# A change to a kernel

A Trainium2 kernel in raw Bass. Each change is traced through the code before it is run; then its result is given, and at the end why.

## The inputs

From the reference program:

~~~python
D_MODEL = 1024
BATCH = 1
SEQ = 1024
DEPTH = 1
MIX_WIDTH = D_MODEL
ATT_WIDTH = MIX_WIDTH // 2
POOL_WIDTH = MIX_WIDTH - ATT_WIDTH
HEAD_DIM = 64
N_Q_HEADS = ATT_WIDTH // HEAD_DIM
N_KV_HEADS = 2
Q_PER_KV = N_Q_HEADS // N_KV_HEADS
KV_WIDTH = N_KV_HEADS * HEAD_DIM
Q_BLOCK = 128
GRID_W = 64
AXIS_ROPE_DIM = HEAD_DIM // 2
ROPE_THETA = 10000.0
POOL_WINDOWS = (2, 4, 8, 16)
N_POOL_GROUPS = len(POOL_WINDOWS)
POOL_GROUP_DIM = POOL_WIDTH // N_POOL_GROUPS
IN_PROJ_WIDTH = ATT_WIDTH + 2 * KV_WIDTH + POOL_WIDTH
D_FF = 2816
CONV_W = 3
N_MOD = 6
EPS = 1e-6
CTX_LEN = 256
W_CONV = 512
W_FNO = 512
N_FGROUPS = 4
N_HEADS = 8
W_ATTN = N_HEADS * HEAD_DIM
WIN_H = 8
WIN_W = 16
Q_BLOCK_W = 16
K_BLOCK_W = 2 * WIN_W
N_BRANCH = 3
NEG_INF = -1e30
D_IN = 4 * W_CONV + 2 * W_FNO + 4 * W_ATTN + N_BRANCH * D_MODEL
KV_LO = 4 * W_CONV + 2 * W_FNO + W_ATTN
KV_HI = KV_LO + 2 * W_ATTN
_drawn_inputs = setup_inputs
def setup_inputs(seed=0):
    out = dict(first_inputs(seed))
    for name, value in second_inputs(seed + 1).items():
        if name != "x":
            out[name + "_2"] = value
    return out
def setup_inputs(seed=0):
    import zlib
    import numpy as np
    out = dict(_drawn_inputs(seed))
    spreads = {}
    factors = {'b_ada': 5.099,
     'norm1_g': 8.0,
     'q_norm_g': 8.0,
     'k_norm_g': 8.0,
     'pool_scale': 2.876,
     'norm2_g': 8.0,
     'conv_b': 8.0,
     'ctx_2': 6.136,
     'c_ctx_2': 2.859,
     'norm_g_2': 3.98,
     'b_ada_2': 8.0,
     'b_in_2': 8.0,
     'b_conv_2': 64.0,
     'rpb_2': 200.0}
    for name, (base, spread) in spreads.items():
        noise = np.random.default_rng([zlib.crc32(name.encode()), seed]).standard_normal(out[name].shape)
        drawn = base * np.exp(spread * noise) if base else spread * noise
        out[name] = __import__('jax').numpy.asarray(drawn.astype(out[name].dtype))
    for name, factor in factors.items():
        out[name] = (out[name] * factor).astype(out[name].dtype)
    return out
~~~

## The kernel

This version passes the check below. Parts that the changes do not touch are left out, as marked.

~~~python
import math
from contextlib import ExitStack, contextmanager
import numpy as np
import concourse.bass as bass
from concourse import mybir
F32 = mybir.dt.float32
F32R = mybir.dt.float32r
ACT = mybir.ActivationFunctionType
ALU = mybir.AluOpType
AX = mybir.AxisListType
P = 128
D = 1024
T = 1024
KD = D // P
TT = T // P
HALF = 512
# ... lines 17 to 26 left out
KH, KW, QW = 8, 32, 16
NLOC = 12 * KW
NB = GRID // QW
# ... lines 30 to 32 left out
KCS = [min(max(n * QW - 8, 0), GRID - KW) for n in range(NB)]
# ... lines 34 to 49 left out
IN_ORDER = ("k", "p0", "q0", "p1", "m0", "q1", "p2", "m1", "q2", "p3", "m2", "q3", "m3", "v")
MIX_AT = [IN_ORDER.index(f"m{g}") for g in range(4)]
POOL_AT = [IN_ORDER.index(f"p{g}") for g in range(4)]
TURN_AT = [IN_ORDER.index(name) for name in ("k", "q0", "q1", "q2", "q3")]
# ... lines 54 to 59 stand in the diff
_n = N_OUT1 + KD
for _g in GROUPS:
    N_UP.append(_n)
    N_DOWN.append(_n + 2 * _g)
# ... lines 64 to 66 left out
N_GF = N_F + 8
N_GC = N_GF + 16
N_A = N_GC + 16
N_GA = N_A + 16
# ... lines 71 to 77 stand in the diff
    NVEC += _w
_CONSTS = [("ident", 128), ("headmean", 128), ("rot", 128), ("headsel", 2), ("one", 1), ("eps", 1), ("zero", 1), ("edge", 64)]
CCOL, NCONST = {}, 0
for _name, _w in _CONSTS:
    CCOL[_name] = NCONST
    NCONST += _w
class Steps:
    def __init__(self, eng, sem):
        self.eng, self.sem, self.done, self.before = eng, sem, 0, 0
    def did(self, ins):
        ins.then_inc(self.sem, 1)
        self.done += 1
    def settle(self):
        self.eng.wait_ge(self.sem, self.before + self.done)
    @contextmanager
    def loop(self, count, each):
        first = self.done
# ... lines 95 to 97 left out
        assert self.done - first == each, (self.done - first, each)
        self.before, self.done = 0, first + count * each
def build(nc, A, out):
    ctx = ExitStack()
    with ctx:
        BASE = 16512
        def at(name, kb, shape, dt=F32):
            return nc.alloc_sbuf_tensor_at(name, shape, dt, offset=BASE + int(kb * 1024))
        def sem(name):
            return ctx.enter_context(nc.semaphore(name))
# ... lines 108 to 116 left out
        SQ = [at(f"SQ{s}", 64 + 4 * s, [P, T]) for s in range(2)]
# ... lines 118 to 121 left out
        C1B = at("C1B", 80, [P, D])
# ... lines 123 to 126 left out
        ADA1 = [at(f"ADA1{j}", 96 + 16 * j, [P, 4, D]) for j in range(4)]
        C1A = at("C1A", 188, [P, D])
        SQS = at("SQS", 72, [P, T])
        SQ1 = at("SQ1", 64, [P, KD, T])
        ADA2 = [at(f"ADA2{s}", kb, [P, 2, D]) for s, kb in enumerate((8, 152))]
        C2B = [at(f"C2B{v}", 120 + 4 * v, [P, D]) for v in range(2)]
# ... lines 133 to 171 left out
        S = at("S", 0, [P, KD, T])
# ... lines 173 to 176 left out
        ADA5 = at("ADA5", 108, [P, PER_CHUNK, D])
        JUNK = at("JUNK", 144, [P, D])
        C1D = at("C1D", 148, [P, D])
        C2D = [at(f"C2D{v}", 152 + 4 * v, [P, D]) for v in range(2)]
        ADA4 = [at(f"ADA4{s}", 32 + 16 * s, [P, 4, D]) for s in range(2)]
# ... lines 182 to 190 left out
        small = 200 + 1.5625 + 1.8125
        MOD1 = at("MOD1", small, [P, 48])
        MOD2 = at("MOD2", small + 0.1875, [P, 24, 2])
        A1 = at("A1", small + 0.375, [P, KD])
        A2 = at("A2", small + 0.40625, [P, KD])
        A3 = at("A3", small + 0.4375, [P, KD, 2])
        SD = at("SD", small + 0.59375, [P, TT])
        RS = at("RS", small + 0.625, [P, TT])
        QSD = at("QSD", small + 0.65625, [P, TT, NQ])
        RSN = at("RSN", small + 1.15625, [P, TT, NQ])
        NIL = at("NIL", small + 0.5625, [P, 1])
        RC2 = at("RC2", small + 0.5, [P, 2])
        SD2 = at("SD2", small + 0.53125, [P, 2])
        MX = at("MX", small + 1.40625, [P, 8])
        NBI = at("NBI", small + 1.4375, [P, 8])
        SUM = at("SUM", small + 1.46875, [P, 8])
# ... lines 207 to 212 stand in the diff
        def con(name, w, j=0):
            return CON[:, CCOL[name] + j:CCOL[name] + j + w]
        ident, one, eps, zero = con("ident", P), con("one", 1), con("eps", 1), con("zero", 1)
        acc = ctx.enter_context(nc.psum_tensor("acc", [P, 2, T], F32))
        turn = ctx.enter_context(nc.psum_tensor("turn", [P, T], F32))
        bank6 = ctx.enter_context(nc.psum_tensor("bank6", [P, HALF], F32))
        bank7 = ctx.enter_context(nc.psum_tensor("bank7", [P, HALF], F32))
        turns = [turn[:, 0:HALF], turn[:, HALF:], bank7[:, :]]
        consts_in, x_in, rope_in = sem("consts_in"), [sem(f"x_in{k}") for k in range(KD)], sem("rope_in")
        cond_in, cond_ready = sem("cond_in"), sem("cond_ready")
        ada1_in = [sem(f"ada1_in{k}") for k in range(KD)]
        ada2_in = [sem("ada2_in0"), sem("ada2_in1")]
        ada4_in, ada5_in = [sem("ada4_in0"), sem("ada4_in1")], sem("ada5_in")
        ada_used = sem("ada_used")
# ... lines 227 to 229 left out
        act_step, dve_step, pool_step = sem("act_step"), sem("dve_step"), sem("pool_step")
        sq_ready, sq_used = sem("sq_ready"), sem("sq_used")
        sd_ready, rs_ready, rb_done = sem("sd_ready"), sem("rs_ready"), sem("rb_done")
# ... lines 233 to 239 stand in the diff
        mixh_ready = sem("mixh_ready")
        kst_act, kst_dve = sem("kst_act"), sem("kst_dve")
        vt_done, vh_ready, vl_ready = sem("vt_done"), sem("vh_ready"), sem("vl_ready")
# ... lines 243 to 276 left out
        def _(sp):
            def load_w(n, slot, name, index, k, first=False):
                if not first:
# ... lines 280 to 284 left out
            sp.dma_start(VEC[:, :], A["vecs"]).then_inc(consts_in, 16)
            sp.dma_start(CON[:, :], A["consts"]).then_inc(consts_in, 16)
            sp.dma_start(C1A[:, :], A["conds"][0]).then_inc(cond_in, 16)
# ... lines 288 to 290 left out
            for k in range(KD):
                if k == 1:
                    for _ in range(2):
                        load_w(w8, w8, "w8", w8, KD, first=True)
                        w8 += 1
                sp.dma_start(ADA1[k // 2][:, 2 * (k % 2):2 * (k % 2) + 2, :], A["ada"][2 * k:2 * k + 2].rearrange("a p i -> p a i")
                             ).then_inc(ada1_in[k], 16)
# ... lines 298 to 300 left out
            sp.wait_ge(mods_ready, 2)
            sp.dma_start(COS[:, :], A["rope"][0]).then_inc(rope_in, 16)
            sp.dma_start(SIN[:, :], A["rope"][1]).then_inc(rope_in, 16)
            sp.wait_ge(mods_ready, 4)
            for v in range(2):
                sp.dma_start(C2B[v][:, :], A["conds"][1 + v]).then_inc(cond_in, 16)
            def load_ada2(h):
                if h >= 2:
                    sp.wait_ge(ada_used, 16 + 2 * h - 2)
                sp.dma_start(ADA2[h % 2][:, :, :], A["ada"][48 + 2 * h:50 + 2 * h].rearrange("a p i -> p a i")
# ... lines 311 to 313 left out
            sp.wait_ge(mods_ready, KD)
# ... lines 315 to 327 left out
            def load_ada4(j):
                if j >= 2:
                    sp.wait_ge(ada_used, 28 + 4 * (j - 1))
                i = ADA_LATE[4 * j]
                sp.dma_start(ADA4[j % 2][:, :, :], A["ada"][i:i + 4].rearrange("a p i -> p a i")).then_inc(ada4_in[j % 2], 16)
# ... lines 333 to 344 left out
            for g, gk in enumerate(GROUPS):
                for s in range(2):
                    load_w(N_UP[g] + s, s, "w8", w8 + s, KD)
                if g == 0:
# ... lines 349 to 351 left out
                    for c in range(4):
                        if c > 0:
                            for n in range(2, 6) if c == 1 else range(2 * c + 2, 2 * c + 4):
                                load_w(n + N_UP[0], n % 2, "w8", n + w8, KD)
                            sp.wait_ge(ada_used, 52 + PER_CHUNK * c)
# ... lines 357 to 368 left out
                name, first = ("w8", w8) if gk == KD else ("w6", 0)
# ... lines 370 to 434 left out
        def _(pool):
            steps = Steps(pool, pool_step)
            def split_w(n, slot, k, first=False):
                pool.wait_ge(w_in[slot], (n - slot) * 8 + 16)
                if not first:
                    pool.wait_ge(acc_done, n - 1)
                f, h = WF[slot][:, :, :].rearrange("p k n -> p (k n)"), WH[slot][:, :, :].rearrange("p k n -> p (k n)")
                pool.tensor_tensor(h[:, 0:FEW], f[:, 0:FEW], zero.to_broadcast([P, FEW]), ALU.add).then_inc(w_hi, 1)
                pool.tensor_scalar(h[:, FEW:k * P], f[:, FEW:k * P], 1.0, 1.0, ALU.mult, ALU.mult).then_inc(w_hi, 1)
# ... lines 444 to 446 left out
            pool.wait_ge(consts_in, 32)
            for n in range(N_OUT1 + 1):
                split_w(n, n % 2, 1 if n in MIXES else KD, first=n < 2)
            def stack_queries(it, s, step, done=None):
                if step == 0:
                    pool.wait_ge(qh_ready, it * 2 + (s + 1))
                    steps.did(pool.tensor_tensor(QL[:, :, :], QN[:, :, span(it * 256 + 128 * s)], QH[:, :, :].bitcast(F32),
                                                 ALU.subtract))
                else:
                    b = step - 1
                    steps.settle()
# ... lines 458 to 460 left out
                    pool.tensor_tensor(dst, QL[64 * b:64 * b + 64, :, :],
                                       zero[64 * b:64 * b + 64, :].unsqueeze(2).to_broadcast([HD, 4, P]), ALU.add
                                       ).then_inc(qst_pool, 1)
                    pool.wait_ge(qst_pool, it * 4 + (2 * s + b + 1))
            def normalise(it, u):
                pool.wait_ge(rc_ready, it * 16 + (u + 1))
                x, r = EX[u % 4], RC[:, u % 4:u % 4 + 1]
                pool.tensor_tensor(x[:, 0:FEW], x[:, 0:FEW], r.to_broadcast([P, FEW]), ALU.mult).then_inc(exn_ready, 1)
                pool.tensor_scalar(x[:, FEW:], x[:, FEW:], r, 1.0, ALU.mult, ALU.mult).then_inc(exn_ready, 1)
# ... lines 470 to 484 left out
            pool.tensor_tensor(NIL[:, :], zero, zero, ALU.add).then_inc(ml_ready, 1)
# ... lines 486 to 490 left out
            with steps.loop(3, 2) as it:
# ... lines 492 to 503 left out
            def normalise2(u0, u):
                pool.wait_ge(rc_ready, u0 + (64 + u + 1))
                x, r = EX2[u % 4], RC[:, u % 2:u % 2 + 1]
                pool.tensor_tensor(x[:, 0:FEW], x[:, 0:FEW], r.to_broadcast([P, FEW]), ALU.mult).then_inc(exn2_ready, 1)
                pool.tensor_scalar(x[:, FEW:], x[:, FEW:], r, 1.0, ALU.mult, ALU.mult).then_inc(exn2_ready, 1)
# ... lines 509 to 525 left out
        def _(pe):
            def context_gemm(context, slot, k_n=KD):
                for k in range(k_n):
                    for w, x in ((WH, HCH), (WH, HCL), (WL, HCH)):
# ... lines 530 to 535 stand in the diff
                    pe.wait_ge(acc_read, n)
                if context is not None:
                    context_gemm(context, 0)
                def products(k, s, w, x):
# ... lines 540 to 543 left out
                for k in range(KD - 1):
                    pe.wait_ge(hh_ready, q * KD + k + 1)
                    for s in range(2):
                        products(k, s, WH, HH)
                        products(k, s, WL, HH)
# ... lines 549 to 554 stand in the diff
                    products(KD - 1, s, WH, HH)
                    products(KD - 1, s, WL, HH)
                    products(KD - 1, s, WH, HL).then_inc(acc_done, 1)
            def halves_pair(n, q, context=None):
# ... lines 559 to 625 left out
            def stats(q, sums, h=None):
                pe.wait_ge(sq_summed, norm_step(q, h))
                for t in token_tiles(h):
                    mm = pe.matmul(bank6[:, t:t + 1], sums[:, P * t:P * t + P], one, start=True, stop=True)
# ... lines 630 to 635 left out
            pe.wait_ge(consts_in, 32)
            stats(0, SQ1[:, 0, :])
            spread_rs(0)
            def rotate(m):
# ... lines 640 to 643 left out
                else:
                    for t in range(TT):
                        mm = pe.matmul(bank6[:, 64 + t * NQ + 2 * (m - 1):64 + t * NQ + 2 * m],
                                       CV[n % 2][:, P * t:P * t + P], con("headsel", 2), start=True, stop=True)
                    mm.then_inc(qstat_done, 1)
                if m > 0:
                    pe.wait_ge(post_done, TURN_AT[m - 1] + 1)
                for c in range(2):
# ... lines 652 to 657 stand in the diff
                mm = pe.matmul(turn[:, HALF * c:HALF * c + HALF], con("headmean", P), CV[0][:, HALF * c:HALF * c + HALF],
                               start=True, stop=True)
            mm.then_inc(kms_done, 1)
            for n in range(2, N_OUT1 - 1):
# ... lines 662 to 708 left out
            def attend(it, last):
                def values(q, b):
# ... lines 711 to 713 left out
                    for k in range(TT):
                        if k % 4 == 0:
                            pe.wait_ge(ptl_ready, now + (2 + k // 4 + 1))
                        for x in (PTH, PTL):
                            mm = pe.matmul(bank6[:, P * c:P * c + 2 * P], VTOK[:, k, b % 2, :], x[:, k, c:c + 2, :],
# ... lines 719 to 739 left out
            pe.matmul(bank6[0:1, 0:1], one, one, start=True, stop=True).then_inc(pv_done, 2)
# ... lines 741 to 948 left out
            def channels(it):
# ... lines 950 to 955 left out
                pe.matmul(bank6[0:1, 0:P], FE[:, QT:QT + 1], COS_C, start=True, stop=True)
                pe.matmul(bank6[:, P:P + 1], COS_C, ALT[:, 2:3], start=True, stop=True).then_inc(chan_done, 1)
            def tokens(it):
                pe.wait_ge(vw_ready, it * 2 + 2)
                for i, bank in enumerate((bank7, bank7, bank6, bank6)):
# ... lines 961 to 994 left out
        def _(act):
            steps = Steps(act, act_step)
# ... lines 997 to 1006 left out
            def root(q, h=None):
                tiles = slice(0, TT) if h is None else slice(4 * h, 4 * h + 4)
                act.wait_ge(stat_done, norm_step(q, h))
                act.activation(SD[:, tiles], bank6[:, tiles], ACT.Sqrt, bias=eps, scale=1.0 / D).then_inc(sd_ready, 1)
# ... lines 1011 to 1023 left out
                            root(q, 1)
            act.wait_ge(cond_in, 16)
            act.activation(C1A[:, :], C1A[:, :], ACT.Silu).then_inc(cond_ready, 1)
            for k in range(KD):
# ... lines 1028 to 1033 stand in the diff
            for v in range(2):
                act.activation(C2B[v][:, :], C2B[v][:, :], ACT.Silu).then_inc(cond_ready, 1)
            modulate(0, lambda k: MOD1[:, k:k + 1], range(6, KD))
            def pool_first(g):
# ... lines 1038 to 1044 left out
            for n in range(N_OUT1 - 1):
# ... lines 1046 to 1050 left out
                if n == MIX_AT[3]:
                    act.activation(MH[:, KD - 1, :], src, ACT.Copy, scale=vec("pool_scale", 3)).then_inc(mixh_ready, 1)
                elif n in POOLS:
                    act.activation(EV[slot][:, :], src, ACT.Copy).then_inc(acc_read, 1)
                elif n in MIXES:
                    g = MIXES[n]
                    act.activation(EV[slot][:, :], src, ACT.Copy, scale=vec("pool_scale", g)).then_inc(acc_read, 1)
                    act.wait_ge(acc_read, n + 1)
                    act.activation(MH[:, 4 + g, :], EV[slot][:, :], ACT.Copy).then_inc(mixh_ready, 1)
                else:
# ... lines 1061 to 1063 left out
                    steps.did(act.activation(CV[slot][:, :], src, ACT.Square))
                    act.activation(EV[slot][:, :], src, ACT.Copy, scale=vec("k_norm_g" if n == 0 else "q_norm_g")
                                   ).then_inc(acc_read, 1)
                    act.wait_ge(acc_read, n + 1)
                    steps.settle()
# ... lines 1069 to 1075 left out
            act.activation(QSD[:, :, :], bank6[:, 64:64 + TT * NQ].rearrange("p (t h) -> p t h", h=NQ), ACT.Sqrt, bias=eps,
# ... lines 1077 to 1117 left out
            def other_parts(it, b):
                act.wait_ge(pv_done, it * 8 + (2 * b + 4))
                act.wait_ge(o_ready, it * 4 + (b + 1))
                act.activation(OTMP[0:64, :], bank6[64:128, :], ACT.Copy).then_inc(otmp_ready, 1)
# ... lines 1122 to 1129 left out
            act.activation(C1B[:, :], C1B[:, :], ACT.Silu).then_inc(cond_ready, 1)
# ... lines 1131 to 1156 left out
            for c in (C1D, *C2D):
                act.activation(c[:, :], c[:, :], ACT.Silu).then_inc(cond_ready, 1)
            def gated_chunk(g, it):
# ... lines 1160 to 1170 left out
                act.activation(EV[0][:, :], CV[0][:, :], ACT.Silu).then_inc(silu_done, 1)
                act.wait_ge(gated, it * 3 + (3 * f0 + 3))
                act.activation(GH[:, block_of(it), :], CV[0][:, :], ACT.Copy).then_inc(gh_ready, 1)
            for g, gk in enumerate(GROUPS):
# ... lines 1175 to 1178 left out
                if g == 2:
                    act.wait_ge(cstat_done, 1)
                    act.activation(SD2[:, :], bank6[:, 16:18], ACT.Sqrt, bias=eps, scale=1.0 / D).then_inc(csd_ready, 1)
# ... lines 1182 to 1199 left out
            def queries(p, src):
                for half in range(2):
                    dst = Q2[:, HALF * half:HALF * half + HALF].rearrange("p (n r c) -> p n r c", n=NB, c=QW)
                    ins = act.activation(dst, src[:, HALF * half:HALF * half + HALF].rearrange("p (r n c) -> p n r c", n=NB, c=QW),
                                         ACT.Identity, bias=column_at(BQ8, p), scale=-SCALE)
                ins.then_inc(acc_read, 1)
            def context_values(p, src):
                act.activation(VT2[:, NB * HALF:], src[:, 0:CTX], ACT.Identity, bias=b_in(p + 32)).then_inc(c2_read, 1)
            def local_values(p, src):
                v = src.rearrange("p (r c) -> p r c", c=GRID)
                for b in range(NB):
                    dst = VT2[:, HALF * b:HALF * b + HALF].rearrange("p (r c) -> p r c", c=KW)
                    ins = act.activation(dst, v[:, :, KCS[b]:KCS[b] + KW], ACT.Identity, bias=b_in(p + 32))
                ins.then_inc(acc_read, 1)
            def branch_gate(p, src):
                act.activation(CBF[:, block_of(p), :], src, ACT.Silu, bias=b_in(p + 36)).then_inc(acc_read, 1)
# ... lines 1216 to 1229 left out
            def turned_first(it, u):
# ... lines 1231 to 1233 left out
                act.activation(PT2[u % 2][:, 0:HALF], bank6[:, :], ACT.Copy).then_inc(pt2_ready, 1)
# ... lines 1235 to 1326 left out
            def channels(it):
# ... lines 1328 to 1330 left out
                act.activation(ALT[:, 3:4], bank6[:, P:P + 1], ACT.Copy).then_inc(vw_ready, 1)
            def tokens(it):
                act.wait_ge(seq_done, it + 1)
                act.activation(SB[:, :], bank6[:, :], ACT.Copy).then_inc(sb_ready, 1)
                act.wait_ge(y_ready, it * 2 + 3)
                act.activation(BRH[:, block_of(it), :], CV[1][:, :], ACT.Copy).then_inc(brh_ready, 1)
            def project(it):
# ... lines 1338 to 1347 left out
                act.activation(EV[1][:, :], acc[:, 1, :], ACT.Silu, bias=b_in(it + 20)).then_inc(acc_read, 1)
# ... lines 1349 to 1365 left out
            with act.Fori(0, 4) as it:
                n = it * 4 + N_A
                for j, (s, b0, fn) in enumerate(((0, 0, ACT.Identity), (1, 8, ACT.Identity), (0, 4, ACT.Identity),
                                                 (1, 12, ACT.Silu))):
# ... lines 1370 to 1378 left out
        def _(dve):
            steps = Steps(dve, dve_step)
            def link(ins):
                steps.did(ins)
                steps.settle()
# ... lines 1384 to 1387 left out
            def normed_chunk(q, k, scale):
                if k >= 3:
                    dve.wait_ge(hl_ready, q * KD + k - 2)
                dve.scalar_tensor_tensor(out=XN[k % 3][:, :], in0=XT[:, k, :], scalar=scale, in1=turn[:, :],
                                         op0=ALU.mult, op1=ALU.mult).then_inc(xn_ready, 1)
            def normed_second(q, k, shift):
                dve.wait_ge(hh_ready, q * KD + k + 1)
                dve.scalar_tensor_tensor(out=HL[:, k, :], in0=XN[k % 3][:, :], scalar=shift, in1=HH[:, k, :].bitcast(F32),
                                         op0=ALU.add, op1=ALU.subtract).then_inc(hl_ready, 1)
            def add_half(q, h, gate, stream):
                x = stream[:, KD - 1, HALVES[h]]
                dve.scalar_tensor_tensor(out=x, in0=acc[:, 1, HALVES[h]], scalar=gate(KD - 1), in1=x, op0=ALU.mult, op1=ALU.add
                                         ).then_inc(half_added, 1)
            def sum_half(q, h):
                dve.wait_ge(half_squared, 2 * (q - 1) + h + 1)
                dve.tensor_tensor(SQS[:, HALVES[h]], SQS[:, HALVES[h]], turn[:, HALVES[h]], ALU.add).then_inc(sq_summed, 1)
# ... lines 1404 to 1409 left out
            def normed_by_halves(q, n, gate, scale, shift):
                def first(h, k):
                    if k >= 3:
                        dve.wait_ge(hl_ready, chunk_base(q) + h * KD + k - 2)
                    dve.scalar_tensor_tensor(out=XN[k % 3][:, HALVES[h]], in0=XT[:, k, HALVES[h]], scalar=scale(k),
                                             in1=turn[:, HALVES[h]], op0=ALU.mult, op1=ALU.mult).then_inc(xn_ready, 1)
                def second(h, k):
                    dve.wait_ge(hh_ready, chunk_base(q) + h * KD + k + 1)
                    dve.scalar_tensor_tensor(out=HL[:, k, HALVES[h]], in0=XN[k % 3][:, HALVES[h]], scalar=shift(k),
                                             in1=HH[:, k, HALVES[h]].bitcast(F32), op0=ALU.add, op1=ALU.subtract
                                             ).then_inc(hl_ready, 1)
                for h in range(2):
                    dve.wait_ge(rb_done, norm_step(q, h))
                    for k in range(KD):
                        first(h, k)
                        if h == 0 and k == 0:
                            second_half(q, n, gate, XT)
                        if k > 0:
                            second(h, k - 1)
                        if h == 0 and k == 1:
                            sum_half(q, 1)
# ... lines 1431 to 1439 stand in the diff
                if k < KD - 1:
# ... lines 1441 to 1449 stand in the diff
            invert(0)
            first_products(1)
            for k in range(KD):
# ... lines 1453 to 1462 stand in the diff
                normed_chunk(0, k, A1[:, k:k + 1])
                if k > 0:
                    normed_second(0, k - 1, MOD1[:, k - 1:k])
            normed_second(0, KD - 1, MOD1[:, KD - 1:KD])
            dve.wait_ge(rope_in, 32)
            for b in (UP, *WINS):
                steps.did(dve.memset(b[:, 0:PAD], 0.0))
                steps.did(dve.memset(b[:, PAD + T:], 0.0))
            steps.settle()
            def rope(n, m):
                dst = KN[:, :] if m == 0 else QN[:, m - 1, :]
                e = EV[n % 2]
                steps.settle()
                if n > 0:
                    dve.wait_ge(post_done, n)
                if m == 0:
                    dve.wait_ge(ksd_ready, 1)
                    link(dve.reciprocal(CV[1][:, :], CV[1][:, :]))
                dve.wait_ge(acc_read, n + 1)
                steps.did(dve.tensor_tensor(ROPE1[:, :], e[:, :], COS[:, :], ALU.mult))
                dve.wait_ge(rot_done, m + 1)
                link(dve.tensor_tensor(ROPE2[:, :], turn[:, :], SIN[:, :], ALU.mult))
                if m == 0:
                    link(dve.tensor_tensor(ROPE1[:, :], ROPE1[:, :], ROPE2[:, :], ALU.add))
                    dve.tensor_tensor(dst, ROPE1[:, :], CV[1][:, :], ALU.mult).then_inc(post_done, 1)
                else:
                    dve.tensor_tensor(dst, ROPE1[:, :], ROPE2[:, :], ALU.add).then_inc(post_done, 1)
# ... lines 1490 to 1499 left out
            def windows(n, g):
# ... lines 1501 to 1508 left out
                link(dve.tensor_tensor(WINS[0][:, 1:T + 2 * PAD], UP[:, 1:T + 2 * PAD], UP[:, 0:T + 2 * PAD - 1], ALU.add))
                h = 1
                while 2 * h < w:
                    a, b = WINS[r], WINS[1 - r]
                    lo, hi = 2 * h, T + 2 * PAD - 2 * h + 1
                    link(dve.tensor_tensor(b[:, lo:hi], a[:, lo + h:hi + h], a[:, lo - h:hi - h], ALU.add))
# ... lines 1515 to 1517 left out
                steps.did(dve.tensor_tensor(win[:, PAD:PAD + 8], win[:, PAD:PAD + 8], edge[:, 0:8], ALU.mult))
                link(dve.tensor_tensor(win[:, PAD + T - 8:PAD + T], win[:, PAD + T - 8:PAD + T], edge[:, 8:16], ALU.mult))
                dve.scalar_tensor_tensor(out=UP[:, PAD:PAD + T], in0=win[:, PAD:PAD + T], scalar=1.0 / w, in1=UP[:, PAD:PAD + T],
                                         op0=ALU.mult, op1=ALU.subtract).then_inc(pooled, 1)
# ... lines 1522 to 1526 left out
            def modulation2(w, t, conds, junk):
                if t < 16:
                    link(dve.scalar_tensor_tensor(out=junk[:, :], in0=w, scalar=1.0, in1=conds[1][:, :], op0=ALU.mult, op1=ALU.mult,
                                                  accum_out=MOD2[:, t, 1:2]))
                modulation(w, conds[0], MOD2[:, t, 0:1])
            ada2_next = 0
            for n in range(N_OUT1 - 1):
# ... lines 1534 to 1545 left out
                elif n == MIX_AT[3]:
                    dve.wait_ge(mixh_ready, 4)
                    dve.scalar_tensor_tensor(out=ML[:, KD - 1, :], in0=acc[:, n % 2, :], scalar=vec("pool_scale", 3),
                                             in1=MH[:, KD - 1, :].bitcast(F32), op0=ALU.mult, op1=ALU.subtract
# ... lines 1550 to 1577 left out
            def gather_o(it, b):
# ... lines 1579 to 1585 left out
                dve.tensor_tensor(OT[64:128, 2 * g:2 * g + 2, :], o[:, :, 1, :], m[:, :, 1, :], ALU.add).then_inc(o_ready, 1)
# ... lines 1587 to 1609 left out
            dve.tensor_copy(MX[:, 6:7], eps).then_inc(mods_ready, 1)
            def residual_tiles(n0, gate, q=None, arrivals=None, stream=XT, before_last=None):
                def pair(it):
                    for s in range(2):
# ... lines 1614 to 1617 left out
                        dve.scalar_tensor_tensor(out=x, in0=acc[:, s, :], scalar=gate(it * 2 + s), in1=x,
                                                 op0=ALU.mult, op1=ALU.add).then_inc(acc_read, 1)
                        if q is not None and not (isinstance(it, int) and it == 0 and s == 0):
                            sum_squares(it * 2 + (s - 1), 1 - s)
                def sum_squares(k, slot):
                    dve.wait_ge(sq_ready, k + (square_base(q) + 1))
                    if isinstance(k, int) and k == 0:
                        ins = dve.tensor_copy(SQS[:, :], SQ[slot][:, :])
                    else:
                        dve.wait_ge(sq_used, k + square_base(q))
                        ins = dve.tensor_tensor(SQS[:, :], SQS[:, :], SQ[slot][:, :], ALU.add)
                    ins.then_inc(sq_used, 1)
# ... lines 1630 to 1655 left out
                            link(dve.tensor_tensor(MOD1[:, 16:24], MOD1[:, 16:24], vec("b_ada", 16, 8), ALU.add))
# ... lines 1657 to 1671 left out
                link(dve.tensor_tensor(MOD1[:, 24:40], MOD1[:, 24:40], vec("b_ada", 24, 16), ALU.add))
# ... lines 1673 to 1685 left out
            def gated_chunk(g, it):
# ... lines 1687 to 1694 left out
                dve.tensor_tensor(CV[0][:, :], EV[0][:, :], CV[1][:, :], ALU.mult).then_inc(gated, 1)
# ... lines 1696 to 1709 left out
                link(dve.tensor_tensor(MOD1[:, 40:48], MOD1[:, 40:48], vec("b_ada", 40, 8), ALU.add))
# ... lines 1711 to 1804 left out
            def fold(it):
# ... lines 1806 to 1816 left out
                steps.settle()
                pairs = F4[:, 0, :].rearrange("p (t a) -> p a t", a=2)
                link(dve.tensor_reduce(ALT[:, 0:2], pairs, AX.X, ALU.add))
                dve.scalar_tensor_tensor(out=ALT[:, 2:3], in0=ALT[:, 0:1], scalar=FE[:, QT:QT + 1], in1=ALT[:, 1:2],
                                         op0=ALU.add, op1=ALU.subtract).then_inc(fold_ready, 1)
            def unfold(it):
                dve.wait_ge(sb_ready, it + 1)
                y = CV[0]
                dve.tensor_tensor(y[:, 0:HALF].rearrange("p (m a) -> p a m", a=2), bank7[:, :].rearrange("p (a m) -> p a m", a=2),
                                  SB[:, :].rearrange("p (a m) -> p a m", a=2), ALU.subtract)
                dve.tensor_tensor(y[:, HALF + 1:T:2], bank7[:, HALF - 1:QT - 1:-1], SB[:, HALF - 1:QT - 1:-1], ALU.add)
                dve.tensor_tensor(y[:, HALF + 2:T:2], bank7[:, QT - 1:0:-1], SB[:, QT - 1:0:-1], ALU.add).then_inc(y_ready, 1)
                steps.did(dve.tensor_copy(y[:, HALF:HALF + 1], ALT[:, 3:4]))
                dve.wait_ge(y_ready, it * 2 + 2)
                steps.settle()
                dve.wait_ge(acc_read, it * 2 + (N_F + 2))
                dve.tensor_tensor(CV[1][:, :], y[:, :], EV[1][:, :], ALU.mult).then_inc(y_ready, 1)
# ... lines 1834 to 1838 left out
            with steps.loop(3, 10) as it:
# ... lines 1840 to 1842 left out
            with dve.Fori(0, KD) as it:
                dve.wait_ge(acc_read, it * 2 + (N_GF + 2))
                dve.tensor_tensor(S[:, bass.ds(it, 1), :], EV[0][:, :], EV[1][:, :], ALU.mult).then_inc(post_done, 2)
            def gates(n0, last=False):
                with steps.loop(KD, 1) as it:
                    s = S[:, bass.ds(it, 1), :]
                    dve.wait_ge(acc_read, it * 2 + (n0 + 2))
                    link(dve.tensor_tensor(CV[0][:, :], EV[0][:, :], EV[1][:, :], ALU.mult))
                    if last:
                        dve.tensor_tensor(s, s, CV[0][:, :], ALU.add).then_inc(sums_ready, 1)
# ... lines 1853 to 1855 left out
                    else:
                        dve.tensor_tensor(s, s, CV[0][:, :], ALU.add).then_inc(post_done, 2)
# ... lines 1858 to 1860 left out
            with steps.loop(4, 5) as it:
                n = it * 4 + N_A
                dve.wait_ge(acc_read, n + 2)
                dve.tensor_tensor(CV[1][:, :], EV[0][:, :], EV[1][:, :], ALU.mult).then_inc(post_done, 2)
                dve.wait_ge(post_done, n + 2)
                def tap(i):
                    return vec("w_conv_2", it + 4 * i)
                link(dve.tensor_scalar(CV[0][:, :], CV[1][:, :], tap(1), vec("b_conv_2", it), ALU.mult, ALU.add))
                link(dve.scalar_tensor_tensor(out=CV[0][:, 1:T], in0=CV[1][:, 0:T - 1], scalar=tap(0), in1=CV[0][:, 1:T],
                                              op0=ALU.mult, op1=ALU.add))
                link(dve.scalar_tensor_tensor(out=CV[0][:, 0:T - 1], in0=CV[1][:, 1:T], scalar=tap(2), in1=CV[0][:, 0:T - 1],
                                              op0=ALU.mult, op1=ALU.add))
                dve.wait_ge(acc_read, n + 3)
                link(dve.tensor_tensor(CV[0][:, :], CV[0][:, :], EV[0][:, :], ALU.mult))
                dve.tensor_copy(MX[:, 6:7], eps).then_inc(post_done, 1)
                dve.wait_ge(acc_read, n + 4)
                dve.tensor_tensor(CV[0][:, :], CV[0][:, :], EV[1][:, :], ALU.mult).then_inc(y_ready, 1)
                dve.wait_ge(brh_ready, it + 5)
                steps.did(dve.tensor_tensor(BRL[:, bass.ds(it, 1), :], CV[0][:, :], BRH[:, bass.ds(it, 1), :].bitcast(F32),
                                            ALU.subtract))
                steps.settle()
# ... lines 1882 to 1888 left out
            for h, half in enumerate(HALVES):
                dve.wait_ge(rb_done, norm_step(3, h))
                for k in range(KD):
                    dve.scalar_tensor_tensor(out=XT2[:, k, half], in0=XT2[:, k, half], scalar=vec("final_g_2", k),
                                             in1=turn[:, half], op0=ALU.mult, op1=ALU.mult).then_inc(out_ready, 1)
# ... lines 1894 to 1899 left out
def tiles_of(w):
    i, o = w.shape
    return np.ascontiguousarray(w.reshape(i // P, P, o // P, P).transpose(2, 1, 0, 3)).reshape(o // P, P, -1)
def cols_of(v):
    return np.asarray(v).reshape(-1, P).T
def layout(x):
    f = {k: np.asarray(v) for k, v in x.items()}
    vec = {
        "b_ada": cols_of(f["b_ada"]), "norm1_g": cols_of(f["norm1_g"]), "pool_scale": cols_of(f["pool_scale"]),
        "norm2_g": cols_of(f["norm2_g"]), "conv_w": cols_of(f["conv_w"]), "conv_b": cols_of(f["conv_b"]),
# ... lines 1910 to 1916 stand in the diff
    place = {"k": 4, "v": 5, **{f"q{i}": i for i in range(4)}, **{f"p{g}": 6 + g for g in range(4)}}
    stream = [tin[[place[name] for name in IN_ORDER if name in place]], tiles_of(f["w_out"][0])]
    w6, f0 = None, 0
    for gk in GROUPS:
        stream.append(np.stack([tup[f0:f0 + gk], tup[FC + f0:FC + f0 + gk]], axis=1).reshape(2 * gk, P, -1))
        down = tiles_of(w_down[f0 * P:(f0 + gk) * P])
# ... lines 1923 to 1927 left out
    w2 = tiles_of(f["w_in_2"][0])
    col = {name: o // P for name, o in (("a_x", 0), ("a_b", 512), ("a_c", 1024), ("a_z", 1536), ("f_u", 2048), ("f_z", 2560),
                                        ("q", 3072), ("k", 3584), ("v", 4096), ("c_z", 4608), ("g_a", 5120), ("g_f", 6144),
                                        ("g_c", 7168))}
    def in_turn(names, count):
        return w2[[col[name] + i for i in range(count) for name in names]]
    stream += [in_turn(("k", "q", "v", "c_z"), 4), in_turn(("f_u", "f_z"), 4), in_turn(("g_f",), 8), in_turn(("g_c",), 8),
# ... lines 1935 to 1941 stand in the diff
    r = np.arange(P)
    con[:, CCOL["headmean"]:CCOL["headmean"] + P] = (r[:, None] // HD == r[None, :] // HD) / HD
    rot = np.zeros((P, P))
    for i in range(P):
# ... lines 1946 to 1950 left out
    con[:, CCOL["headsel"]:CCOL["headsel"] + 2] = r[:, None] // HD == np.arange(2)[None, :]
    con[:, CCOL["one"]] = 1.0
    con[:, CCOL["eps"]] = EPS
    for g, w in enumerate(POOL_W):
        t = np.r_[0:8, T - 8:T]
        count = np.minimum(t + w // 2 - 1, T - 1) - np.maximum(t - w // 2, 0) + 1
        con[:, CCOL["edge"] + 16 * g:CCOL["edge"] + 16 * g + 16] = w / count
    inv = (1.0 / (10000.0 ** (np.arange(0, 32, 2, dtype=np.float32) / 32))).astype(np.float32)
    pos = np.stack([np.repeat(np.arange(ROWS), GRID), np.tile(np.arange(GRID), ROWS)]).astype(np.float32)
    d = r % HD
    ang = pos[d // 32] * inv[d % 16][:, None]
    rope = np.stack([np.cos(ang), np.sin(ang)]).astype(np.float32)
    query, key = np.arange(P), np.arange(NLOC)
    bias = np.full((NQ, P, 6, NLOC), NEG, np.float32)
    for half in range(2):
        qr, kr = 8 * half + query // QW, 4 * half + key // KW
        r0 = np.clip(qr - KH // 2, 0, ROWS - KH)
        row_ok = (kr[None] >= r0[:, None]) & (kr[None] < r0[:, None] + KH)
        for kind, b in enumerate((0, 1, 3)):
            qc, kc = QW * b + query % QW, KCS[b] + key % KW
            c0 = np.clip(qc - QW // 2, 0, GRID - QW)
            ok = row_ok & (kc[None] >= c0[:, None]) & (kc[None] < c0[:, None] + QW)
            dr = np.clip(kr[None] - qr[:, None] + KH - 1, 0, 2 * KH - 2)
            dc = np.clip(kc[None] - qc[:, None] + QW - 1, 0, 2 * QW - 2)
            bias[:, :, 3 * half + kind] = np.where(ok[None], f["rpb_2"][0][:, dr, dc], np.float32(NEG))
    t = np.arange(QT)
    angle = lambda m: 2 * np.pi / T * (np.outer(t, m) % T)
    ang_c = 2 * np.pi / P * (np.outer(r, r) % P)
    rows = lambda m: m.reshape(2, P, QT).transpose(1, 0, 2).reshape(P, -1)
    norm = 1.0 / math.sqrt(T * P)
    signs = 1.0 - 2.0 * (t % 2)
    sin_odd = np.sin(angle(2 * t + 1))
    sin_odd[0] = signs
    dft = np.concatenate([rows(np.cos(angle(2 * t))), rows(np.cos(angle(2 * t + 1))), rows(np.sin(angle(2 * t))), rows(sin_odd),
                          np.cos(ang_c) * norm, np.sin(ang_c) * norm, np.tile(signs, (P, 1))], axis=1).astype(np.float32)
    return {
        "ctxT": np.ascontiguousarray(f["ctx_2"][0].T).reshape(KD, P, CTX), "bias": bias, "dft": dft, "w4": w4,
        "xT": np.ascontiguousarray(f["x"][0].T).reshape(KD, P, T),
        "vecs": np.ascontiguousarray(np.concatenate([vec[n] for n, _ in _VECS], axis=1)),
        "consts": con, "rope": rope,
        "w8": np.concatenate(stream), "w6": w6, "w1": np.ascontiguousarray(f["w_pool"][0]),
        "ada": ada, "conds": conds,
    }
def kernel(**inputs):
# ... lines 1995 to 2003 left out
    return np.ascontiguousarray(r.results[0]["out_xT"].reshape(D, T).T).reshape(1, T, D)
~~~

## The check

Each version is built for the chip and then run in the instruction-level simulator with its race detector on. The run must end, and the outputs must be finite and agree with the reference within bounds. A version can fail by a data race, a semaphore race, a deadlock, NaN or inf, wrong values, a read of memory that it has not written, or a refusal by the build. The simulator fills memory that was never written with NaN and refuses most reads of bytes that still belong to an earlier tile.

## Change 1, to the kernel above

~~~diff
--- before.py
+++ after.py
@@ -54,6 +54,7 @@
 MIXES, POOLS = {n: g for g, n in enumerate(MIX_AT)}, {n: g for g, n in enumerate(POOL_AT)}
 TURNS = {n: m for m, n in enumerate(TURN_AT)}
 ADA_LATE, ADA_FFN, PER_CHUNK = list(range(16, 40)), [*range(40, 48), *range(60, 72)], 5
+ON_TENSOR = 2
 ADA2_AT = {0: 3, 3: 3, 5: 3, 7: 3}
 ADA2_BEHIND = {7: 3, 8: 4, 9: 5}
 N_UP, N_DOWN = [], []
@@ -71,7 +72,7 @@
 N_OUT2 = N_GA + 16
 _VECS = [("b_ada", 48), ("norm1_g", 8), ("pool_scale", 4), ("norm2_g", 8), ("conv_w", 132), ("conv_b", 44),
          ("b_ada_2", 24), ("norm_g_2", 8), ("b_in_2", 64), ("w_conv_2", 12), ("b_conv_2", 4), ("final_g_2", 8),
-         ("q_norm_g", 1), ("k_norm_g", 1)]
+         ("q_norm_g", 1), ("k_norm_g", 1), ("c", 8)]
 VCOL, NVEC = {}, 0
 for _name, _w in _VECS:
     VCOL[_name] = NVEC
@@ -207,6 +208,7 @@
         RC = at("RC", small + 1.5, [P, 8])
         DG = [at(f"DG{s}", small + 1.625 + 0.5 * s, [P, P]) for s in range(2)]
         BQ8 = at("BQ8", small + 1.53125, [P, 8])
+        CCOLS = at("CCOLS", small + 1.5625, [P, KD])
         def vec(name, j=0, w=1):
             c = VCOL[name] + j
             return VEC[:, c:c + w] if isinstance(j, int) else VEC[:, bass.ds(c, w)]
@@ -233,7 +235,7 @@
         xn_ready, hh_ready, hl_ready = sem("xn_ready"), sem("hh_ready"), sem("hl_ready")
         sq_summed, stat_done = sem("sq_summed"), sem("stat_done")
         half_done, half_added, half_squared = sem("half_done"), sem("half_added"), sem("half_squared")
-        mods_ready = sem("mods_ready")
+        mods_ready, ccols_ready, scale_done = sem("mods_ready"), sem("ccols_ready"), sem("scale_done")
         sqh_ready, qstat_done, rot_done, kms_done = sem("sqh_ready"), sem("qstat_done"), sem("rot_done"), sem("kms_done")
         ksd_ready, qsd_ready, pooled, plh_ready, pll_ready = (
             sem("ksd_ready"), sem("qsd_ready"), sem("pooled"), sem("plh_ready"), sem("pll_ready"))
@@ -530,6 +532,13 @@
                         mm = pe.matmul(context[:, 0:CTX], w[slot][:, k, :], x[:, k, :],
                                        start=(k == 0 and w is WH and x is HCH), stop=(k == k_n - 1 and w is WL))
                 mm.then_inc(c2_done, 1)
+            def scale_of(k):
+                pe.wait_ge(ada1_in[k], 16)
+                w = ADA1[k // 2][:, 2 * (k % 2) + 1, :]
+                for i in range(KD):
+                    mm = pe.matmul((bank7, bank6)[k % 2][:, k:k + 1], w[:, P * i:P * i + P], CCOLS[:, i:i + 1],
+                                   start=(i == 0), stop=(i == KD - 1))
+                mm.then_inc(scale_done, 1)
             def first_pair(n, q, context=None):
                 pe.wait_ge(w_split, n + 2)
                 if n >= 2:
@@ -549,6 +558,8 @@
                     pe.wait_ge(hl_ready, q * KD + k + 1)
                     for s in range(2):
                         products(k, s, WH, HL)
+                    if k + ON_TENSOR + 1 < KD:
+                        scale_of(k + ON_TENSOR + 1)
                 pe.wait_ge(hh_ready, q * KD + KD)
                 pe.wait_ge(hl_ready, q * KD + KD)
                 for s in range(2):
@@ -652,6 +663,8 @@
                     mm = pe.matmul(turn[:, HALF * c:HALF * c + HALF], con("rot", P), EV[n % 2][:, HALF * c:HALF * c + HALF],
                                    start=True, stop=True)
                 mm.then_inc(rot_done, 1)
+            pe.wait_ge(ccols_ready, 1)
+            scale_of(ON_TENSOR)
             first_pair(N_IN, 0)
             pe.wait_ge(sqh_ready, 1)
             for c in range(2):
@@ -1028,6 +1041,7 @@
                 act.wait_ge(x_in[k], 16)
                 act.activation(SQ1[:, k, :], XT[:, k, :], ACT.Square).then_inc(sq_ready, 1)
             act.wait_ge(consts_in, 32)
+            act.activation(CCOLS[:, :], vec("c", 0, KD), ACT.Silu).then_inc(ccols_ready, 1)
             root(0)
             modulate(0, lambda k: MOD1[:, k:k + 1], range(0, 6))
             act.wait_ge(cond_in, 48)
@@ -1431,9 +1445,9 @@
                         if h == 0 and k == 3:
                             invert(q, 1)
                     second(h, KD - 1)
-            def modulation(w, cond, out):
+            def modulation(w, cond, out, used=1):
                 ins = dve.scalar_tensor_tensor(out=w, in0=w, scalar=1.0, in1=cond[:, :], op0=ALU.mult, op1=ALU.mult, accum_out=out)
-                ins.then_inc(ada_used, 1)
+                ins.then_inc(ada_used, used)
             for k in range(1, KD):
                 dve.wait_ge(sq_ready, k + 1)
                 ins = dve.tensor_tensor(SQ1[:, 0, :], SQ1[:, 0, :], SQ1[:, k, :], ALU.add)
@@ -1441,9 +1455,15 @@
                     link(ins)
             ins.then_inc(sq_summed, 1)
             dve.tensor_copy(MX[:, 5:6], eps).then_inc(sq_used, KD)
+            dve.wait_ge(consts_in, 32)
+            steps.did(dve.tensor_scalar(MOD1[:, KD + ON_TENSOR:2 * KD], vec("b_ada", KD + ON_TENSOR, KD - ON_TENSOR), 1.0, None,
+                                        ALU.add))
             dve.wait_ge(cond_ready, 1)
             def first_products(k):
                 dve.wait_ge(ada1_in[k], 16)
+                if k >= ON_TENSOR:
+                    modulation(ADA1[k // 2][:, 2 * (k % 2), :], C1A, MOD1[:, k:k + 1], used=2)
+                    return
                 for b in range(2):
                     modulation(ADA1[k // 2][:, 2 * (k % 2) + b, :], C1A, MOD1[:, KD * b + k:KD * b + k + 1])
             first_products(0)
@@ -1453,10 +1473,17 @@
                 if k > 1:
                     first_products(k)
                 link(dve.tensor_copy(MX[:, 6:7], eps))
-                both, biases = MOD1[:, k:KD + k + 1:KD], vec("b_ada", 0, 2 * KD)[:, k:KD + k + 1:KD]
-                link(dve.tensor_tensor(both, both, biases, ALU.add))
-                dve.scalar_tensor_tensor(out=A1[:, k:k + 1], in0=MOD1[:, KD + k:KD + k + 1], scalar=1.0,
-                                         in1=vec("norm1_g", k), op0=ALU.add, op1=ALU.mult).then_inc(mods_ready, 1)
+                if k < ON_TENSOR:
+                    both, biases = MOD1[:, k:KD + k + 1:KD], vec("b_ada", 0, 2 * KD)[:, k:KD + k + 1:KD]
+                    link(dve.tensor_tensor(both, both, biases, ALU.add))
+                    dve.scalar_tensor_tensor(out=A1[:, k:k + 1], in0=MOD1[:, KD + k:KD + k + 1], scalar=1.0,
+                                             in1=vec("norm1_g", k), op0=ALU.add, op1=ALU.mult).then_inc(mods_ready, 1)
+                else:
+                    steps.did(dve.tensor_tensor(MOD1[:, k:k + 1], MOD1[:, k:k + 1], vec("b_ada", k), ALU.add))
+                    dve.wait_ge(scale_done, k - ON_TENSOR + 1)
+                    dve.scalar_tensor_tensor(out=A1[:, k:k + 1], in0=(bank7, bank6)[k % 2][:, k:k + 1], scalar=MOD1[:, KD + k:KD + k + 1],
+                                             in1=vec("norm1_g", k), op0=ALU.add, op1=ALU.mult).then_inc(mods_ready, 1)
+                    steps.settle()
                 dve.wait_ge(mods_ready, k + 1)
                 if k == 0:
                     dve.wait_ge(rb_done, 1)
@@ -1910,7 +1937,7 @@
         "b_ada_2": cols_of(f["b_ada_2"]), "norm_g_2": cols_of(f["norm_g_2"]), "b_in_2": cols_of(f["b_in_2"]),
         "w_conv_2": cols_of(f["w_conv_2"]), "b_conv_2": cols_of(f["b_conv_2"]), "final_g_2": cols_of(f["final_g_2"]),
         "q_norm_g": np.concatenate([f["q_norm_g"][0]] * 2)[:, None],
-        "k_norm_g": np.concatenate([f["k_norm_g"][0]] * 2)[:, None],
+        "k_norm_g": np.concatenate([f["k_norm_g"][0]] * 2)[:, None], "c": cols_of(f["c"].reshape(-1)),
     }
     w_in, w_up, w_down = (f[k][0] for k in ("w_in", "w_up", "w_down"))
     tin, tup = tiles_of(w_in), tiles_of(w_up)
@@ -1935,7 +1962,9 @@
                in_turn(("a_x", "a_c", "a_b", "a_z"), 4), in_turn(("g_a",), 8), tiles_of(f["w_out_2"][0])]
     w4 = np.concatenate([tiles_of(f[name][0]) for name in ("w_br_f_2", "w_br_c_2", "w_br_a_2")])
     ada = np.concatenate([f["w_ada"][0].T, f["w_ada_2"][0].T]).reshape(72, P, D)
-    ada = ada[[c for k in range(KD) for c in (k, KD + k)] + list(range(2 * KD, 72))]
+    scale1 = tiles_of(f["w_ada"][0][:, D:2 * D])
+    first = [w for k in range(KD) for w in (ada[k], scale1[k] if k >= ON_TENSOR else ada[KD + k])]
+    ada = np.concatenate([np.stack(first), ada[2 * KD:]])
     conds = np.ascontiguousarray(np.stack([np.broadcast_to(f[k].reshape(1, D), (P, D)) for k in ("c", "c_2", "c_ctx_2")]))
     con = np.zeros((P, NCONST), np.float32)
     con[:, CCOL["ident"]:CCOL["ident"] + P] = np.eye(P)
~~~

### Trace

1. The diff in order.
- `ON_TENSOR = 2`, a constant.
- `_VECS` gains `("c", 8)`, so VEC and the DRAM `vecs` grow by 8 columns.
- `CCOLS` [P, 8] is placed at `small + 1.5625`.
- Semaphores `ccols_ready` and `scale_done` are new.
- `scale_of(k)` on TensorE reads ADA1 and CCOLS and writes column k of bank7 (even k) or bank6 (odd k).
- `first_pair` calls `scale_of(k + 3)`, and `scale_of(2)` precedes it.
- ScalarE writes CCOLS with Silu.
- `modulation` takes `used`. VectorE presets MOD1[10:16], forms one product for k >= 2, and builds A1 from PSUM.
- The host adds "c" and replaces scale rows 2..7 of `ada` by tiles.

2. Space. The old `_VECS` sum is 48+8+4+8+132+44+24+8+64+12+4+8+1+1 = 366; the new one is 374, or 1496 bytes. `small` is 200 + 1.5625 + 1.8125 KiB. The consts are 453 floats, 1812 bytes, which fits 1856, and the other term is 1600 bytes, which holds 1496. VEC's placement line is left out, but the terms match. CCOLS takes 32 bytes: 1.5625 to 1.59375. BQ8 ends at 1.5625 and DG0 begins at 1.625. No overlap shows.

3. Host layout. `tiles_of(w_ada[:, D:2D])` gives [o tile, input p, input tile i, output column], flattened to [8, 128, 1024]. Entry k, column 128*i+o, is w[128i+p, D+128k+o]. `first` holds 16 arrays in the order shift k, scale k; with `ada[16:]` the total is 72. The DMA puts 2k and 2k+1 at rows `2 * (k % 2)` and +1 of `ADA1[k // 2]`, and `scale_of` picks the +1 row. `cols_of(c)` gives column i, partition p = c[128i+p]. The Trainium skill's TensorE page states a matmul as lhsT.T @ rhs, so summing i = 0..7 gives scale[128k+o]. The product is right.

4. CCOLS: who writes before the read? ScalarE waits `consts_in` 32, then Silu increments `ccols_ready`; TensorE waits `ccols_ready` 1 before `scale_of(2)`. Later calls are behind it in the same queue. Closed. ScalarE writes it before `root(0)`, and TensorE issues stats and spread before the wait, so neither blocks the other.

5. Arithmetic of A1. VectorE sets MOD1[10:16] = b_ada[10:16] + 1 after `consts_in` 32. For k = 2, A1 = (bank7[:, 2] + MOD1[10]) * norm1_g = (scale + bias + 1) * g, equal to the old formula. Is the preset settled? `steps.did` counts it, and the `link` in iteration 0 waits for the total. The products for k >= 2 write only MOD1[:, k], so the preset is not overwritten. `MOD1[:, k]` from accum_out is followed by `link(MX)`, then the bias add is counted and `steps.settle()` precedes `normed_chunk`. ScalarE's use of the shift follows xn_ready, and `normed_second` follows too. Closed.

6. Operand legality. `in0` is in PSUM, the scalar and `in1` in SBUF: one PSUM tensor input, starting at partition 0. The matmuls are fp32 [128,128] by [128,1] into PSUM columns, the form of `stats`. The banks are acc 4, turn 2, bank6, bank7, total 8.

7. Do the groups disturb each other? Each `scale_of` issues its eight matmuls consecutively into one bank, with start on the first. The interleaved products go to acc. In bank6, the clear touches bits, not data, and the stats columns are single finished matmuls. Nothing open is lost.

8. Could bank6 collide with `root(0)`, which reads bank6[:, 0:8]? `scale_of(3)` is in trip k = 0 after `hl_ready` 1. That follows invert(0), which depends on ScalarE's `sd_ready`, and `hh_ready` 1 also follows `root(0)` on ScalarE. Ordered.

9. Could TensorE write the bank VectorE is reading? Trip k issues `scale_of(k+3)` after `hl_ready` k+1. That increment is `normed_second(0, k)`, in VectorE iteration k+1, after A1[k+1] was read and `mods_ready` k+2 waited. k+1 and k+3 share a bank. k = 1: `scale_of(4)` on bank7 after A1[2]. k = 4: `scale_of(7)` on bank6 after A1[5]. `scale_of(3)` may run beside the A1[2] read, but in the other bank. After the loop TensorE waits `hl_ready` 8, after A1[7], so rotate's bank6 writes are ordered as well.

10. Is there a cycle? VectorE iteration k waits `scale_done` k-1. Value 1 comes before `first_pair`; value 2 needs `hl_ready` 1 from iteration 1; value 6, `scale_of(7)`, needs `hl_ready` 5 from iteration 5, before iteration 7. Weights: `w_split` 2 needs the two loads issued at k == 1 in the SP queue. ScalarE pauses after modulate 0..5 for `cond_in` 48, whose DMAs need `mods_ready` 4, which needs `scale_of(3)` in trip 0. `hh_ready` 6 is enough for trip 4. No cycle.

11. ADA1 gains a TensorE reader: can a later load overwrite early? C2B at 120 to 128 lies on ADA1[1], rows for k = 3; its load waits `mods_ready` 4, which follows `scale_done` 2. ADA2[1] at 152 to 160 lies on the k = 7 rows. The lines around its first call are left out, but the wait for `mods_ready` KD between them is printed, which implies `scale_done` 6. COS and SIN wait `mods_ready` 2, rows of k = 0, which TensorE never reads. VectorE's in-place products write the shift row, `scale_of` the neighbour row. VectorE's memsets follow `scale_done` 6.

12. `ada_used`: 4 + 6*2 = 16, the old total, so waits such as 16 + 2h - 2 keep their meaning. `mods_ready` still gains one per k. `scale_done` has one producer and grows monotonically.

13. Does another `first_pair` call repeat `scale_of` with stale ADA1? The printed call is `first_pair(N_IN, 0)`. Norms q >= 1 use `chunk_base(q)` and `half_squared` numbered from q-1, matching `halves_pair`. Any other call site would be in the lines left out; nothing printed shows one.

14. Weighing: no fault was found. The riskiest new access is VectorE's PSUM read of bank7/bank6 beside TensorE's next writes; the `hl_ready` wait before `scale_of(k + ON_TENSOR + 1)` closes it together with the alternating bank. The forecast is a pass, with residual doubt on the omitted call sites and load lines.

Verdict before the run: it passes the check (chance of passing: 89 in 100).

### Result

The version passed the check.

## Why change 1 passed

A near version failed with a data race:

~~~text
PsumBankConflict: PSUM bank conflict (core 0): DVE READ(bank7) and the earlier PE WRITE(bank7) both use PSUM bank 7, partitions 0-31, and nothing orders them: the earlier instruction is PE instruction #41 and engine DVE is only synchronized with PE instructions through #24.
Prior Instruction I-1906 :  PE Matmult out=[dt.float32@bank7_set+3:[[512, 128], [1, 1]]] in=[dt.float32@CCOLS_172_set+4:[[8, 128], [1, 1]], dt.float32@ADA11_74_set+3584:[[4096, 128], [1, 128]]] start_tensor_calc=False stop_tensor_calc=False tile_size=(128, 128) tile_position=(0, 0) 
[cut]
~~~

From that version to this one:

~~~diff
--- before.py
+++ after.py
@@ -537,5 +537,5 @@
                 w = ADA1[k // 2][:, 2 * (k % 2) + 1, :]
                 for i in range(KD):
-                    mm = pe.matmul(bank7[:, k:k + 1], w[:, P * i:P * i + P], CCOLS[:, i:i + 1],
+                    mm = pe.matmul((bank7, bank6)[k % 2][:, k:k + 1], w[:, P * i:P * i + P], CCOLS[:, i:i + 1],
                                    start=(i == 0), stop=(i == KD - 1))
                 mm.then_inc(scale_done, 1)
@@ -1482,5 +1482,5 @@
                     steps.did(dve.tensor_tensor(MOD1[:, k:k + 1], MOD1[:, k:k + 1], vec("b_ada", k), ALU.add))
                     dve.wait_ge(scale_done, k - ON_TENSOR + 1)
-                    dve.scalar_tensor_tensor(out=A1[:, k:k + 1], in0=bank7[:, k:k + 1], scalar=MOD1[:, KD + k:KD + k + 1],
+                    dve.scalar_tensor_tensor(out=A1[:, k:k + 1], in0=(bank7, bank6)[k % 2][:, k:k + 1], scalar=MOD1[:, KD + k:KD + k + 1],
                                              in1=vec("norm1_g", k), op0=ALU.add, op1=ALU.mult).then_inc(mods_ready, 1)
                     steps.settle()
~~~

The place most easily broken is PSUM. VectorE reads column k for `A1[:, k:k + 1]` while TensorE runs ahead with the next `scale_of`. In trip 0 of `first_pair`, `scale_of(3)` waits only for `hl_ready` 1, which `normed_second(0, 0)` gives in VectorE's iteration 1. The read of column 2 comes in iteration 2, after `dve.wait_ge(scale_done, k - ON_TENSOR + 1)` with value 1. Nothing orders that read with `scale_of(3)`.

`(bank7, bank6)[k % 2]` on both sides makes this harmless, because column 2 is in bank7 and column 3 in bank6. The next write to bank7, `scale_of(4)`, waits for `hl_ready` 2, given in iteration 2 after the read and `dve.wait_ge(mods_ready, k + 1)`. The same holds up to `scale_of(7)`, which needs `hl_ready` 5, after the read for k = 5.

The near version kept every column in bank7. Its message names a PE write at `bank7_set+3` with `CCOLS_172_set+4`, which is `scale_of(3)` at i = 4, PE #41. DVE is synchronized only through #24, so the read is likely that of k = 2. Different columns do not help: the Trainium skill's PSUM page states that accesses by different engines collide by bank and quadrant, not by address, and the message applies the bank rule.

The trace in hindsight. The forecast was right. Step 9 decided it: it left `scale_of(3)` beside the read of A1[2] unordered "but in the other bank", and ordered the same-bank pairs k+1 and k+3 through `hl_ready`. The near version's failure is that very pair put into one bank.

Step 11 rests on left-out lines for where COS and SIN lie and for the lines before the first `ADA2` load. Step 13 rests on unprinted lines, and step 2 on the unprinted placement of VEC. The pass settles these doubts for the simulator only. The chip was not run.

To carry over. When a change lets TensorE compute PSUM columns ahead of a VectorE reader, find how many steps ahead the waits let the writer run, and check that a write and a read which nothing orders lie in different banks or quadrants, not merely at different addresses.
